# A change to a kernel

A Trainium2 kernel in raw Bass. Each change is traced through the code before it is run; then its result is given, and at the end why.

## The inputs

From the reference program:

~~~python
D_MODEL = 1024
BATCH = 1
SEQ = 256
DEPTH = 1
N_HEADS = 8
QK_NOPE_DIM = 64
QK_ROPE_DIM = 32
V_HEAD_DIM = 64
Q_LORA_RANK = 256
KV_LORA_RANK = 256
ROPE_THETA = 10000.0
ATTN_WIDTH = N_HEADS * V_HEAD_DIM
Q_BLOCK = 128
FOURIER_GROUPS = 8
FOURIER_GROUP_DIM = 64
FOURIER_WIDTH = FOURIER_GROUPS * FOURIER_GROUP_DIM
N_BRANCHES = 2
N_EXPERT_GROUPS = 4
EXPERTS_PER_GROUP = 8
N_EXPERTS = N_EXPERT_GROUPS * EXPERTS_PER_GROUP
TOP_K_INNER = 2
D_EXPERT = 256
N_ADA = 6
EPS = 1e-6
IN_SIZES = (Q_LORA_RANK, KV_LORA_RANK, QK_ROPE_DIM, FOURIER_WIDTH, N_BRANCHES * D_MODEL)
IN_SPLITS = tuple(int(v) for v in np.cumsum(IN_SIZES)[:-1])
IN_COLS = int(sum(IN_SIZES))
DEPTH_2 = 2
GRID_W = 64
CTX_LEN = 256
HEAD_DIM = 64
NA_HEADS = D_MODEL // 2 // HEAD_DIM
NA_WIN_ROWS = 8
NA_WIN_COLS = 16
DIFF_HEAD_DIM = 64
DIFF_V_DIM = 2 * DIFF_HEAD_DIM
DIFF_HEADS = D_MODEL // 2 // DIFF_V_DIM
NA_WIDTH = NA_HEADS * HEAD_DIM
DIFF_QK_WIDTH = DIFF_HEADS * 2 * DIFF_HEAD_DIM
N_MOD = 9
def setup_inputs(seed=0):
    out = dict(first_inputs(seed))
    for name, value in second_inputs(seed + 1).items():
        if name != "x":
            out[name + "_2"] = value
    return out
def setup_inputs(seed=0):
    import zlib
    import numpy as np
    out = dict(_drawn_inputs(seed))
    spreads = {}
    factors = {'g_norm_mix': 8.0,
     'g_q_lat': 8.0,
     'g_kv_lat': 8.0,
     'b_gates': 8.0,
     'g_norm_ffn': 2.821,
     'b_router_group': 6.133,
     'b_router_expert': 8.0,
     'na_rpb_2': 6.134}
    for name, (base, spread) in spreads.items():
        noise = np.random.default_rng([zlib.crc32(name.encode()), seed]).standard_normal(out[name].shape)
        drawn = base * np.exp(spread * noise) if base else spread * noise
        out[name] = __import__('jax').numpy.asarray(drawn.astype(out[name].dtype))
    for name, factor in factors.items():
        out[name] = (out[name] * factor).astype(out[name].dtype)
    return out
~~~

## The kernel

This version passes the check below. Parts that the changes do not touch are left out, as marked.

~~~python
import concourse.bass as bass
from concourse import mybir
from contextlib import ExitStack
import numpy as np
P = 128
D = 1024
KD = D // P
S = 256
TB = S // P
EPS = 1e-6
H1, NOPE, ROPE, VD = 8, 64, 32, 64
QKD = NOPE + ROPE
LORA = 256
KL = LORA // P
NG, NE8 = 4, 8
NEXP = NG * NE8
FU = 256
# ... lines 18 to 24 left out
PAGE = 2048
SLOTS = 3
UNIT_PAGES = 3
MSLOTS = 2
ADA, FIN, MOD0, MOD1 = 0, 48, 64, 136
NMOD = 208
_o = 0
VCOL = {}
for _n, _w in (("g_mix", 8), ("g_ffn", 8), ("g_fin1", 8), ("norm_g", 48), ("g_fin2", 8), ("b_gates", 16),
               ("conv_w", 24), ("g_q", 2), ("g_kv", 2), ("c", 24), ("subln", 1)):
    VCOL[_n] = _o
    _o += _w
NVEC = _o
PAGE_AT, _n = {}, 0
for _name, _c in (("win_q", 1), ("win_kv", 1), ("win_f", 2), ("win_g", 8), ("uq", 1), ("uk", 1),
                  ("uv", 1), ("br", 4), ("wout", 4), ("moe", NEXP * UNIT_PAGES), ("ctx_ff", FF_UNITS * UNIT_PAGES),
                  ("ff00", FF_UNITS * UNIT_PAGES), ("proj_a", 6), ("proj_b", 6), ("aout", 4),
                  ("ff01", FF_UNITS * UNIT_PAGES), ("ff10", FF_UNITS * UNIT_PAGES), ("cin", 12), ("cout", 4),
                  ("ff11", FF_UNITS * UNIT_PAGES)):
# ... lines 44 to 49 stand in the diff
    MOD_AT[_name] = _n
    _n += _c
# ... lines 52 to 56 left out
def build(nc, pages, mpages, acts, vecs, mbias, small):
# ... lines 58 to 60 left out
    with ctx:
# ... lines 62 to 64 left out
        def sem(name):
            if name not in sems:
                sems[name] = ctx.enter_context(nc.semaphore(name))
            return sems[name]
        raw = sb("raw", [P, SLOTS, PAGE])
# ... lines 70 to 73 left out
        HT = sb("HT", [P, KD, S])
        CT = sb("CT", [P, KD, S])
        YH = sb("YH", [P, KD, S], f32r)
        YL = sb("YL", [P, KD, S], f32r)
        YCH = sb("YCH", [P, KD, S], f32r)
        YCL = sb("YCL", [P, KD, S], f32r)
        XR = sb("XR", [P, KD, S])
        RT = sb("RT", [P, 2 * S])
        NA_ = sb("NA_", [P, KD])
        HG = sb("HG", [P, KD])
        MODT = sb("MODT", [P, NMOD, 2])
        MB = sb("MB", [P, NMOD, 2])
        V = sb("V", [P, NVEC])
# ... lines 87 to 93 left out
        IDENT = sb("IDENT", [P, P])
        ROTB = sb("ROTB", [P, P])
        WRT = sb("WRT", [P, KD, NG + NEXP])
# ... lines 97 to 102 left out
        WKR = CTf[:, 1280:1536].rearrange("p (k n) -> p k n", k=KD)
# ... lines 104 to 108 left out
        ST = sb("ST", [P, 32])
        R = sb("R", [P, 11008])
        def reg(off, *dims, parts=P):
            n = int(np.prod(dims))
            v = R[0:parts, off:off + n]
            names = "abcd"[:len(dims)]
            if len(dims) == 1:
                return v
# ... lines 117 to 122 stand in the diff
        AK = reg(4864, 2, S, parts=QKD)
        U2 = reg(4096, TB, 2, 512)
# ... lines 125 to 133 left out
        RW = reg(4096, 8, 80)
# ... lines 135 to 153 left out
        ACC, GU, MODB, MISC = (0, 1, 2, 3), (4, 5), 6, 7
        slot = [sem(f"page_in_{i}") for i in range(SLOTS)]
# ... lines 156 to 158 left out
        s_page = sem("page_used")
        s_macc = sem("mod_summed")
        s_modp = sem("mod_product")
        s_tile = sem("tile_done")
        s_fa = sem("act_read_tile")
# ... lines 164 to 167 left out
        s_mx = sem("mod_step")
        s_mk, s_msk = sem("mask_product"), sem("mask_copied")
        s_silu = sem("silu_done")
# ... lines 171 to 176 stand in the diff
        done = [0]
        def tile(name, n, banks, reader, page=None, own=None, free=None):
            for i in range(n):
                ends = page(i) if callable(page) else None if page is None else page + i
                if own is not None:
                    ready = own
                elif ends is None:
                    done[0] += 1
                    ready = (s_tile, done[0])
                else:
                    ready = (s_page, ends + 1)
# ... lines 188 to 195 left out
        PA = PAGE_AT
        def sums(name, page):
            tile(name, 4, ACC, "dve", page=lambda i: page if i == 3 else None)
        tile("ss0", 1, (MISC,), "act")
        tile("q", 1, (0,), "act", PA["win_q"])
# ... lines 201 to 215 stand in the diff
            if 2 <= h < H1 + 2:
                tile(f"pt{h - 2}", 1, ((2, 5)[h % 2],), None, free=lambda i, h=h: (sem("pt1"), h - 1))
            if h >= 3 and (h - 3) % 2 == 0:
# ... lines 219 to 228 stand in the diff
        tile("ss2", 1, (MODB,), "act")
        sums("acc_moe", PA["moe"] + NEXP * UNIT_PAGES - 1)
# ... lines 231 to 282 left out
        prev_free, last = {}, {}
# ... lines 284 to 289 left out
        def opened(pe, name, i=0):
            if prev_free[name, i] is not None:
                pe.wait_ge(*prev_free[name, i])
            return bank(name, i)
        def filled(eng, name, i=0):
            eng.wait_ge(*tiles[name, i][1])
            return bank(name, i)
        OPERANDS = {"y": (YH, YL), "yc": (YCH, YCL)}
        NORMS = [
# ... lines 299 to 308 left out
            (HT, "y", "norm_g", 40, MOD1 + 56, MOD1 + 48, 0),
            (HT, None, "g_fin2", 0, None, None, 0),
# ... lines 311 to 316 stand in the diff
        MID_NORM = {"ctx_ff": ((1, "ss3"), (3, "ss4")), "ff00": ((2, "ss5"),), "ff01": (), "ff10": ()}
        PASSES, _u = {}, 0
        for name, n, src, routed, acc, parts in (
                ("moe", NEXP, "y", True, "acc_moe", ((1, (0,)), (MOE_ADA - 1, (0,)), (MOE_CTX - MOE_ADA, (1, 2)),
                                                     (NEXP - MOE_CTX, (1, 2)))),
                ("ctx_ff", FF_UNITS, "yc", False, "acc_ctx", ((1, (1,)), (2, (1,)), (FF_UNITS - 4, (1,)), (1, (1,)))),
                ("ff00", FF_UNITS, "y", False, "acc_00", ((1, (1,)), (1, (1,)), (FF_UNITS - 2, (1,)))),
                ("ff01", FF_UNITS, "y", False, "acc_01", ((2, (1,)), (FF_UNITS - 2, (1,)))),
# ... lines 325 to 345 left out
        def _(sp):
# ... lines 347 to 353 stand in the diff
                sp.dma_start(mraw[:, m % MSLOTS, :], mpages[i * 2 + m]).then_inc(mslot[m % MSLOTS], 16)
            for m in range(MOD_AT["gates"]):
                mod_page(m)
                if m == MOD_AT["gates"] - 3:
# ... lines 358 to 371 stand in the diff
                        page(p)
                    mod_page(MOD_AT["mixer"])
# ... lines 374 to 398 left out
        def _(pe):
# ... lines 400 to 408 left out
            def arrived(p, i=0):
                pe.wait_ge(s_lo, i * 2 * UNIT_PAGES + (p + 1))
                return WH[:, p % SLOTS, :], WL[:, p % SLOTS, :]
            def shaped(pair, pattern, **sizes):
                return [x.rearrange(pattern, **sizes) for x in pair]
            def mod_product(m, i=0, nv=1):
                pe.wait_ge(s_macc, i * 2 + (m + 1))
                if m:
                    pe.wait_ge(s_modev, i * 2 + m)
                for b in range(2):
                    for vi in range(nv):
                        last = mm(PS[MODB][:, S + 2 * b + vi:S + 2 * b + vi + 1], MACC[:, m % 2, vi, b * P:(b + 1) * P],
                                  ONES[:, 0:1], start=True, stop=True, skip_group_check=True)
                last.then_inc(s_modp, 1)
            def norm_chunk(n, c):
                ps = opened(pe, f"ss{n}") if c == 0 else bank(f"ss{n}")
                pe.wait_ge(s_sq, NCH * n + c + 1)
                for k in (2 * c, 2 * c + 1):
                    last = mm(ps[:, 0:S], ONES[:], XR[:, k, :], start=(k == 0), stop=(k == KD - 1), skip_group_check=True)
                if c == NCH - 1:
                    last.then_inc(s_tile, 1)
            def norm(n):
                for c in range(NCH):
                    norm_chunk(n, c)
# ... lines 433 to 445 stand in the diff
                return last
            def linear(p, ps, x, ready=None, k_tiles=KD, wcol=FU, off=0, inc=True):
                w = shaped([a[:, 0:k_tiles * wcol] for a in arrived(p)], "p (k n) -> p k n", k=k_tiles)
                for b in range(2):
                    c = off + b * P
                    for k in range(k_tiles):
                        if ready is not None and b == 0:
                            ready(k)
                        last = mm3(ps[:, b * S:(b + 1) * S], [a[:, k, c:c + P] for a in w], [a[:, k, :] for a in x],
                                   k == 0, k == k_tiles - 1)
                if inc:
                    last.then_inc(s_page, 1)
                return last
            Y, YC = (YH, YL), (YCH, YCL)
            def ff_pass(name, norm_of, between=()):
                p0, u0, n, src, routed, acc, parts = PASSES[name]
# ... lines 462 to 464 left out
                for b in GU:
                    rel = last_read[b]
                    if rel is not None:
# ... lines 468 to 491 stand in the diff
                        else:
                            for at_unit, ss in MID_NORM[name]:
                                if u >= at_unit:
                                    pe.wait_ge(*tiles[ss, 0][2])
# ... lines 496 to 523 left out
            pe.wait_ge(sem("ones"), 1)
# ... lines 525 to 553 stand in the diff
                    for k in range(KL):
# ... lines 555 to 564 stand in the diff
                    for k in range(KL):
# ... lines 566 to 582 stand in the diff
            for t in range(5):
# ... lines 584 to 590 stand in the diff
                    pe.wait_ge(sem("rope1"), 1)
# ... lines 592 to 594 left out
                last.then_inc(s_tile, 1)
            def turn1(h):
# ... lines 597 to 602 left out
                last.then_inc(s_tile, 1)
# ... lines 604 to 622 left out
            pe.wait_ge(s_fd, tiles["f", 1][2][1])
            for t in range(4):
                tb, fp = t // 2, t % 2
                ps = opened(pe, "fd", t)
                for q in range(2):
# ... lines 628 to 633 stand in the diff
                for q in range(2):
                    ft = 2 * t + q
                    for c in range(4):
# ... lines 637 to 669 stand in the diff
                pe.wait_ge(*tiles["ss2", 0][2])
            ff_pass("moe", 1, (lambda: None, lambda: None, context_norm))
            def mid_norm(name, u, n):
                pe.wait_ge(s_modev, MOD_AT[name] + u - 1)
# ... lines 674 to 677 left out
            linear(PA["proj_a"], opened(pe, "kac0"), YC, inc=False, ready=lambda k: y_ready(5, k)).then_inc(s_tile, 1)
            norm(6)
            linear(PA["proj_a"] + 1, opened(pe, "kac1"), YC, inc=False).then_inc(s_tile, 1)
# ... lines 681 to 686 left out
            def values(nm, base):
                for q in range(2):
                    w = shaped(arrived(base + q), "p (k n) -> p k n", k=KD)
                    for c, x in ((0, Y), (1, YC)):
                        ps = opened(pe, f"{nm}{q}", c)
                        for t in range(TB):
                            for k in range(KD):
                                last = mm3x(ps[:, t * S:(t + 1) * S], [a[:, k, t * P:(t + 1) * P] for a in x],
                                            [a[:, k, :] for a in w], k == 0, k == KD - 1)
                    last.then_inc(s_page, 1)
# ... lines 697 to 802 left out
        def _(act):
            f = nc.scalar.activation
            chain = [0]
            def link(ins):
                chain[0] += 1
                ins.then_inc(s_ac, 1)
                act.wait_ge(s_ac, chain[0])
            def free(ins, name, i=0):
                assert tiles[name, i][2][0] is s_fa or tiles[name, i][2][0] == s_fa
                ins.then_inc(s_fa, 1)
# ... lines 813 to 815 left out
            def norm_squares(n, source=None, page=None):
                src = NORMS[n][0]
                if n:
                    act.wait_ge(s_yf, KD * n)
                    act.wait_ge(s_y, KD * SPLITS[n])
                for c in range(NCH):
                    if source is not None:
                        act.wait_ge(s_fd, tiles[source, c][2][1])
                    f(XR[:, 2 * c:2 * c + 2, :], src[:, 2 * c:2 * c + 2, :], ACT.Square).then_inc(s_sq, 1)
                    if page is not None and c < NCH - 1:
                        after(page + c)
            def norm_result(n):
                src, dst, _, _, sc, sh, vi = NORMS[n]
                ps = filled(act, f"ss{n}")
# ... lines 830 to 846 stand in the diff
                act.wait_ge(slot[p % SLOTS], i * (2 * UNIT_PAGES // SLOTS * 16) + 16 * (p // SLOTS + 1))
                f(WH[:, p % SLOTS, :], raw[:, p % SLOTS, :], ACT.Copy).then_inc(s_hi, 1)
            at = [0]
            def after(p):
                while at[0] <= min(p + SLOTS, NPAGES - 1):
                    split(at[0])
                    at[0] += 1
            def ff_pass(name, between=()):
                p0, u0, n, src, routed, acc, parts = PASSES[name]
# ... lines 856 to 875 stand in the diff
                act.dma_start(dst, src).then_inc(sem(s_in), 16)
# ... lines 877 to 879 left out
            for dst, src, s_in in ((POSI, small["pos"].partition_broadcast(QKD), "in_small"),
# ... lines 881 to 888 left out
                act.dma_start(dst, src).then_inc(sem(s_in), 16)
# ... lines 890 to 902 left out
            act.wait_ge(s_fa, tiles["kv", 0][2][1])
            act.wait_ge(s_y, KD)
            f(XR[:, 0:4, :], QL, ACT.Square).then_inc(sem("lat_sq"), 1)
# ... lines 906 to 909 left out
            act.wait_ge(sem("lam_dot"), 1)
# ... lines 911 to 930 stand in the diff
                for qb in range(TB):
# ... lines 932 to 937 left out
            for h in range(H1 + 2):
                if h < H1:
# ... lines 940 to 962 stand in the diff
            ff_pass("ff00", (lambda: None, lambda: norm_result(5)))
            norm_squares(6, "acc_00")
            for dst, src in ((BT0, small["bt"][:, 0:BTN]), (BT1, small["bt"][:, BTN:]), (CSB, small["csb"]),
                             (ROTB[:], small["rotb"])):
                act.dma_start(dst, src).then_inc(sem("in_mid"), 16)
            def two(ps):
                return ps[:, :].rearrange("p (a t) -> p a t", a=2)
# ... lines 970 to 1050 left out
        def _(dve):
            v = nc.vector
            chain = [0]
            def link(ins):
                chain[0] += 1
                ins.then_inc(s_dc, 1)
                dve.wait_ge(s_dc, chain[0])
            def free(ins, name, i=0):
                assert tiles[name, i][2][0] == s_fd
                ins.then_inc(s_fd, 1)
            def vec(name, k, n=1):
                return V[:, VCOL[name] + k:VCOL[name] + k + n]
            def two(ps):
                return ps[:, :].rearrange("p (a t) -> p a t", a=2)
            def mod_sum(m, vectors, i=0):
                w = mraw[:, m % 2, :].rearrange("p (k n) -> p k n", k=KD)
                dve.wait_ge(mslot[m % 2], i * 16 + 16 * (m // 2 + 1))
                if m:
                    dve.wait_ge(s_macc, i * 2 + m)
                for k in range(KD):
                    if k:
                        dve.wait_ge(s_mx, i * 2 * (KD - 1) + ((KD - 1) * m + k))
                    for slot_v, vi in enumerate(vectors):
                        part, c = PS[MISC][:, slot_v * FU:(slot_v + 1) * FU], CA[:, k, vi:vi + 1]
                        out = MACC[:, m % 2, slot_v, :] if k == KD - 1 else part
                        if k == 0:
                            last = v.tensor_scalar(out, w[:, k, :], c, None, ALU.mult)
                        else:
                            last = v.scalar_tensor_tensor(out=out, in0=w[:, k, :], scalar=c, in1=part,
                                                          op0=ALU.mult, op1=ALU.add)
                    last.then_inc(s_mx if k < KD - 1 else s_macc, 1)
# ... lines 1082 to 1087 left out
            def mod_step(m, vectors=(1,), i=0):
                mod_sum(m, vectors, i)
                mod_take(m - 1, i, len(vectors))
            def norm(n):
                src, dst, gname, goff, sc, sh, vi = NORMS[n]
                if n:
                    dve.wait_ge(s_yf, KD * n)
                if sc is None:
                    v.tensor_copy(NA_[:], vec(gname, goff, KD)).then_inc(sem("norm_gain"), 1)
# ... lines 1097 to 1099 left out
                        .then_inc(sem("norm_gain"), 1)
                dve.wait_ge(sem("norm_gain"), n + 1)
# ... lines 1102 to 1117 stand in the diff
                                               op0=ALU.mult, op1=ALU.mult).then_inc(s_xr, 1)
                    if k >= 2 and dst in OPERANDS:
                        q = k - 2
                        hi, lo = OPERANDS[dst]
                        dve.wait_ge(s_yf, KD * n + q + 1)
                        v.scalar_tensor_tensor(out=lo[:, q, :], in0=XR[:, q, :], scalar=MODT[:, sh + q, vi:vi + 1],
                                               in1=hi[:, q, :].bitcast(f32), op0=ALU.add, op1=ALU.subtract)\
                            .then_inc(s_y, 1)
            def split(x, pair, k):
                link(v.tensor_copy(pair[0][:, k, :], x))
                return v.tensor_tensor(pair[1][:, k, :], x, pair[0][:, k, :].bitcast(f32), ALU.subtract)
            def residual(name, coef):
                dst, col = coef
# ... lines 1131 to 1142 left out
            def ff_pass(name, between=()):
                p0, u0, n, src, routed, acc, parts = PASSES[name]
# ... lines 1145 to 1212 left out
            for part in parts:
                link(v.scalar_tensor_tensor(out=ANG, in0=AK, scalar=-part, in1=ANG, op0=ALU.mult, op1=ALU.add))
# ... lines 1215 to 1223 stand in the diff
                for t in range(2 * half, 2 * half + 2):
                    g = vec("g_q", t) if t < KL else vec("g_kv", t - KL)
                    last = v.scalar_tensor_tensor(out=QL[:, t, :], in0=QL[:, t, :], scalar=g,
                                                  in1=RT[:, half * S:(half + 1) * S], op0=ALU.mult, op1=ALU.mult)
# ... lines 1228 to 1247 stand in the diff
            link(v.tensor_scalar(LAMT[:, 4:5], LAMT[:, 4:5], LAM_INIT, None, ALU.add))
            filled(dve, "rot", 4)
            dve.wait_ge(sem("csa"), 1)
            link(v.tensor_tensor(QK, QK, CSA[:, 0:1, :].broadcast_to([QKD, 9, S]), ALU.mult))
            for t in range(5):
                w = 2 if t < 4 else 1
                ps = bank("rot", t)[0:QKD, 0:w * S].rearrange("p (a t) -> p a t", a=w)
                tmp = XR[0:QKD, 0:w, :]
# ... lines 1256 to 1262 stand in the diff
                c = 4 * (h % 2)
                v.tensor_reduce(ST[:, c:c + 2], two(ps), AX.X, ALU.max, negate=True).then_inc(sem("mx1"), 1)
# ... lines 1265 to 1271 left out
            for h in range(H1 + 4):
                if h < H1:
                    max1(h)
                if 1 <= h <= H1:
                    norm1(h - 1)
# ... lines 1277 to 1283 stand in the diff
                tb, fp = t // 2, t % 2
# ... lines 1285 to 1306 stand in the diff
            LG = RW[:, 0, 0:2 * 36].rearrange("p (t n) -> p t n", t=TB)
            def rw(i, *dims, off=0):
# ... lines 1309 to 1320 left out
            dve.wait_ge(*tiles["rt", 0][2])
# ... lines 1322 to 1331 left out
            v.tensor_tensor(oh, eq, over(gs, NG), ALU.is_equal).then_inc(sem("rt_gd"), 1)
            dve.wait_ge(sem("rt_gd"), 1)
# ... lines 1334 to 1352 left out
            v.tensor_tensor(RW[:, 1, 8:10], m2, m1, ALU.subtract).then_inc(sem("rt_d2"), 1)
            dve.wait_ge(sem("rt_exp"), 1)
# ... lines 1355 to 1371 left out
            last.then_inc(sem("comb"), 1)
            free(v.tensor_copy(COMBT, filled(dve, "ct")[0:NEXP, 0:S]), "ct")
            dve.wait_ge(*tiles["ct", 0][2])
# ... lines 1375 to 1490 left out
                split(BV[:, k, :], OPERANDS["yc"], k).then_inc(sem("bv_done"), 1)
# ... lines 1492 to 1516 left out
    def put(name, x, at=0, width=PAGE):
# ... lines 1518 to 1535 left out
    moe = np.concatenate([_ff_pages(a["w_expert_gate"][0, e], a["w_expert_up"][0, e], a["w_expert_down"][0, e])
                          for e in range(NEXP)])
# ... lines 1538 to 1554 left out
    acts = np.stack([tokens(a["x"]), tokens(a["ctx_2"])])
# ... lines 1556 to 1615 left out
~~~

## The check

Each version is built for the chip and then run in the instruction-level simulator with its race detector on. The run must end, and the outputs must be finite and agree with the reference within bounds. A version can fail by a data race, a semaphore race, a deadlock, NaN or inf, wrong values, a read of memory that it has not written, or a refusal by the build. The simulator fills memory that was never written with NaN and refuses most reads of bytes that still belong to an earlier tile.

## Change 1, to the kernel above

~~~diff
--- before.py
+++ after.py
@@ -44,6 +44,12 @@
     PAGE_AT[_name] = _n
     _n += _c
 NPAGES = _n
+G_AT = (4, 5, 6, 10, 11, 12, 13, 14)
+UP_AT = {"uq": 7, "uk": 8, "uv": 9}
+BR_AT = 15
+MIX_ORDER = {**{at: PAGE_AT["win_g"] + q for q, at in enumerate(G_AT)}, **{UP_AT[_k]: PAGE_AT[_k] for _k in UP_AT},
+             **{BR_AT + 2 * (_q % 2) + _q // 2: PAGE_AT["br"] + _q for _q in range(4)}}
+assert sorted(MIX_ORDER) == sorted(MIX_ORDER.values()) == list(range(PAGE_AT["win_g"], PAGE_AT["wout"]))
 MOD_AT, _n = {}, 0
 for _name, _c in (("first", 8), ("gates", 13), ("moe", NEXP), ("ctx_ff", FF_UNITS), ("ff00", FF_UNITS),
                   ("mixer", 1), ("ff01", FF_UNITS), ("ff10", FF_UNITS), ("cin", 6)):
@@ -117,6 +123,7 @@
             return v.rearrange(f"p ({' '.join(names)}) -> p {' '.join(names)}",
                                **{names[i]: dims[i] for i in range(1, len(dims))})
         G = reg(0, 16, S)
+        XS = reg(0, KD, S)
         QK = reg(4096, 9, S, parts=QKD)
         POSI = reg(4096, S, parts=QKD).bitcast(i32)
         ANG = reg(4352, 2, S, parts=QKD)
@@ -171,6 +178,7 @@
         s_sq = sem("norm_squares")
         s_rt, s_ri, s_xr, s_yf, s_y = (sem("norm_root"), sem("norm_coef"), sem("norm_scaled"), sem("norm_result"),
                                          sem("norm_split"))
+        s_xs = sem("norm_plain")
         s_ac, s_dc = sem("act_chain"), sem("dve_chain")
         tiles, order = {}, []
         freed = {"act": 0, "dve": 0}
@@ -201,15 +209,18 @@
         tile("kv", 1, (1,), "act", PA["win_kv"])
         tile("kr", 1, (2,), "act")
         tile("f", 2, (3, 4), "dve", PA["win_f"])
-        tile("sslat", 1, (MISC,), "act")
-        tile("g", 8, (0, 1, 2, 3), "act", PA["win_g"])
+        tile("sslat", 1, (5,), "act")
+        for q in range(3):
+            tile(f"g{q}", 1, (q,), "act", G_AT[q])
         for h in range(4):
-            tile(f"qh{h}", 1, ((4, 5)[h % 2],), "act", page=PA["uq"] if h == 3 else None)
+            tile(f"qh{h}", 1, ((4, 5)[h % 2],), "act", page=UP_AT["uq"] if h == 3 else None)
         for h in range(2):
-            tile(f"kh{h}", 1, ((4, 5)[h % 2],), "dve", page=PA["uk"] if h == 1 else None)
+            tile(f"kh{h}", 1, ((4, 5)[h % 2],), "dve", page=UP_AT["uk"] if h == 1 else None)
         tile("v0", 1, (0,), "dve")
-        tile("v1", 1, (1,), "dve", PA["uv"])
+        tile("v1", 1, (1,), "dve", UP_AT["uv"])
         tile("rot", 5, (2, 3, 4, 5, 0), "dve")
+        for q in range(3, 6):
+            tile(f"g{q}", 1, ((1, MISC)[(q - 3) % 2],), "act", G_AT[q])
         for h in range(H1 + 3):
             if h < H1:
                 tile(f"s{h}", 1, ((0, 1)[h % 2],), None, free=lambda i, h=h: (sem("exp1"), h + 1))
@@ -219,10 +230,15 @@
                 tile(f"o{(h - 3) // 2}", 1, ((3, 7)[((h - 3) // 2) % 2],), "dve",
                      own=(sem("o1_done"), (h - 3) // 2 + 1))
         tile("fd", 4, (4, 5), "dve")
+        tile("g6", 1, (2,), "act", G_AT[6])
         tile("fs", 2, (0, 1), "dve")
-        tile("bra", 4, (2, 3), "dve", page=lambda i: PA["br"] + i // 2)
-        tile("brf", 4, (4, 5), "dve", page=lambda i: PA["br"] + 2 + i // 2)
-        tile("wout", 4, (0, 1), "dve", PA["wout"])
+        tile("g7", 1, (5,), "act", G_AT[7])
+        for half in range(2):
+            for kind in range(2):
+                for q in (2 * half, 2 * half + 1):
+                    tile(f"br{'af'[kind]}{q}", 1, ((2, 3), (4, 5))[kind][q % 2:q % 2 + 1], "dve",
+                         page=BR_AT + 2 * half + kind if q % 2 else None)
+        tile("wout", 4, (0, 1, 2, 3), "dve", PA["wout"])
         tile("ss1", 1, (MISC,), "act")
         tile("rt", 1, (0,), "dve")
         tile("ct", 1, (1,), "dve")
@@ -311,6 +327,7 @@
         ]
         NCH = 4
         PLAIN = (0, 1)
+        FIRST_OF = {"moe": 1, "ctx_ff": 2, "ff00": 4, "ff01": 7, "ff10": 8, "ff11": 10}
         TAIL = {"ff01": 8, "ff10": 9, "ff11": 11}
         SPLITS = [sum(1 for x in NORMS[:n] if x[1] in OPERANDS) for n in range(len(NORMS) + 1)]
         N_SMALL, N_MID = 12, 4
@@ -347,7 +364,8 @@
             def page(p, i=0):
                 if p >= SLOTS:
                     sp.wait_ge(s_lo, i * 2 * UNIT_PAGES + (p + 1 - SLOTS))
-                sp.dma_start(raw[:, p % SLOTS, :], pages[i * 2 * UNIT_PAGES + p]).then_inc(slot[p % SLOTS], 16)
+                src = MIX_ORDER[p] if p in MIX_ORDER and isinstance(i, int) else i * 2 * UNIT_PAGES + p
+                sp.dma_start(raw[:, p % SLOTS, :], pages[src]).then_inc(slot[p % SLOTS], 16)
             def mod_page(m, i=0):
                 if m >= MSLOTS:
                     sp.wait_ge(s_macc, i * 2 + (m + 1 - MSLOTS))
@@ -358,14 +376,12 @@
                     page(0)
             for p in range(1, SLOTS):
                 page(p)
-            for p in range(SLOTS, PA["win_g"]):
+            MODS_BEHIND = {4: (8, 9), 6: (10,), 7: (11,), 8: (12,), 9: (13,), 11: (14,), 12: (15,), 15: (16,), 18: (17,),
+                           19: (18,), 20: (19,), 21: (20,)}
+            for p in range(SLOTS, PA["moe"]):
                 page(p)
-            m = MOD_AT["gates"]
-            for p in range(PA["win_g"], PA["moe"]):
-                page(p)
-                if m < MOD_AT["moe"]:
+                for m in MODS_BEHIND.get(p, ()):
                     mod_page(m)
-                    m += 1
             for name in ("moe", "ctx_ff", "ff00", "mixer", "ff01", "ff10", "cin", "ff11"):
                 if name == "mixer":
                     for p in range(PA["proj_a"], PA["ff01"]):
@@ -433,13 +449,15 @@
             def y_ready(n, k=KD - 1):
                 pe.wait_ge(s_y, KD * SPLITS[n] + k + 1)
             def first_page(n, ps, x, w):
+                return tile_page(ps, x, w, lambda k: pe.wait_ge(s_yf, KD * n + k + 1), lambda k: y_ready(n, k))
+            def tile_page(ps, x, w, high, low):
                 for k in range(KD):
-                    pe.wait_ge(s_yf, KD * n + k + 1)
+                    high(k)
                     for h in range(2):
                         o = ps[:, h * S:(h + 1) * S]
                         mm(o, w(0, k, h), x[0][:, k, :], start=(k == 0 and h == 0), stop=False, skip_group_check=True)
                         mm(o, w(1, k, h), x[0][:, k, :], start=False, stop=False, skip_group_check=True)
-                    y_ready(n, k)
+                    low(k)
                     for h in range(2):
                         last = mm(ps[:, h * S:(h + 1) * S], w(0, k, h), x[1][:, k, :], start=False, stop=(k == KD - 1),
                                   skip_group_check=True)
@@ -468,24 +486,29 @@
                         pe.wait_ge(*rel)
                 def unit(u, i, vectors):
                     p, U = p0 + UNIT_PAGES * u, u0 + u
-                    if routed:
+                    def mask_product():
                         pe.wait_ge(sem("cmask"), i * 2 + (u + 1))
                         pe.wait_ge(s_modev, i * 2 + (MOD_AT[name] + u - 1))
                         mm(PS[MODB][:, 0:S], ONES[0:NEXP, :], CMASK[:, u % 2, :], start=True, stop=True,
                            skip_group_check=True).then_inc(s_mk, 1)
+                    if routed and u:
+                        mask_product()
                     for j in range(2):
                         w = shaped(arrived(p + j, i), "p (k g n) -> p k g n", k=KD, g=2)
                         pe.wait_ge(s_hid, i * 4 + (2 * U + j + 1))
-                        if u == 0 and j == 0 and norm_of not in PLAIN:
+                        if u == 0 and j == 0:
                             first_page(norm_of, PS[GU[j]], x, lambda a, k, g: w[a][:, k, g, :]).then_inc(s_page, 1)
+                            if routed:
+                                routing()
                             continue
                         for g in range(2):
                             for k in range(KD):
-                                if u == 0 and j == 0 and g == 0:
-                                    y_ready(norm_of, k)
                                 last = mm3(PS[GU[j]][:, g * S:(g + 1) * S], [a[:, k, g, :] for a in w],
                                            [a[:, k, :] for a in x], k == 0, k == KD - 1)
                         last.then_inc(s_page, 1)
+                    if routed and u == 0:
+                        weights()
+                        mask_product()
                     if vectors:
                         if routed:
                             pe.wait_ge(s_msk, i * 2 + (u + 1))
@@ -525,29 +548,34 @@
             for m in range(MOD_AT["gates"]):
                 mod_product(m)
             norm(0)
-            linear(PA["win_q"], opened(pe, "q"), Y, ready=lambda k: y_ready(0, k))
+            w = shaped(arrived(PA["win_q"]), "p (k n) -> p k n", k=KD)
+            first_page(0, opened(pe, "q"), Y, lambda a, k, h: w[a][:, k, h * P:(h + 1) * P]).then_inc(s_page, 1)
             linear(PA["win_kv"], opened(pe, "kv"), Y)
             pe.wait_ge(sem("in_small"), 16 * N_SMALL)
-            pe.wait_ge(s_yf, KD)
+            pe.wait_ge(s_xs, KD)
             ps = opened(pe, "kr")
             for k in range(KD):
-                last = mm(ps[NOPE:QKD, 0:S], WKR[:, k, :], XR[:, k, :], start=(k == 0), stop=(k == KD - 1))
+                last = mm(ps[NOPE:QKD, 0:S], WKR[:, k, :], XS[:, k, :], start=(k == 0), stop=(k == KD - 1))
             last.then_inc(s_tile, 1)
-            for q in range(2):
-                linear(PA["win_f"] + q, opened(pe, "f", q), Y)
+            mod_product(8)
+            linear(PA["win_f"], opened(pe, "f", 0), Y)
+            mod_product(9)
+            linear(PA["win_f"] + 1, opened(pe, "f", 1), Y)
+            mod_product(10)
             ps = opened(pe, "sslat")
             pe.wait_ge(sem("lat_sq"), 1)
             for t in range(2):
                 for k in range(KL):
                     last = mm(ps[:, t * S:(t + 1) * S], ONES[:], XR[:, t * KL + k, :], start=(k == 0), stop=(k == KL - 1))
             last.then_inc(s_tile, 1)
-            m = MOD_AT["gates"]
-            for q in range(8):
-                linear(PA["win_g"] + q, opened(pe, "g", q), Y)
-                mod_product(m)
-                m += 1
+            def gate(q):
+                linear(G_AT[q], opened(pe, f"g{q}"), Y)
+            gate(0)
+            mod_product(11)
+            gate(1)
+            gate(2)
             pe.wait_ge(sem("lat_n"), 1)
-            w = shaped([a[:, 0:KL * H1 * QKD] for a in arrived(PA["uq"])], "p (k h n) -> p k h n", k=KL, h=H1)
+            w = shaped([a[:, 0:KL * H1 * QKD] for a in arrived(UP_AT["uq"])], "p (k h n) -> p k h n", k=KL, h=H1)
             for t in range(4):
                 ps = opened(pe, f"qh{t}")
                 for hh in range(2):
@@ -555,10 +583,9 @@
                         last = mm3(ps[0:QKD, hh * S:(hh + 1) * S], [a[:, k, 2 * t + hh, :] for a in w],
                                    [a[:, k, :] for a in YC], k == 0, k == KL - 1)
                 last.then_inc(s_tile if t < 3 else s_page, 1)
-            mod_product(m)
-            m += 1
+            mod_product(12)
             pe.wait_ge(sem("lat_n"), 2)
-            w = shaped([a[:, 0:KL * H1 * NOPE] for a in arrived(PA["uk"])], "p (k h n) -> p k h n", k=KL, h=H1 // 2)
+            w = shaped([a[:, 0:KL * H1 * NOPE] for a in arrived(UP_AT["uk"])], "p (k h n) -> p k h n", k=KL, h=H1 // 2)
             for t in range(2):
                 ps = opened(pe, f"kh{t}")
                 for hh in range(2):
@@ -566,17 +593,14 @@
                         last = mm3(ps[:, hh * S:(hh + 1) * S], [a[:, k, 2 * t + hh, :] for a in w],
                                    [a[:, KL + k, :] for a in YC], k == 0, k == KL - 1)
                 last.then_inc(s_tile if t < 1 else s_page, 1)
-            mod_product(m)
-            m += 1
-            w = shaped([a[:, 0:KL * H1 * VD] for a in arrived(PA["uv"])], "p (k n) -> p k n", k=KL)
+            mod_product(13)
+            w = shaped([a[:, 0:KL * H1 * VD] for a in arrived(UP_AT["uv"])], "p (k n) -> p k n", k=KL)
             for t in range(TB):
                 ps = opened(pe, f"v{t}")
                 for k in range(KL):
                     last = mm3x(ps[:, :], [a[:, KL + k, t * P:(t + 1) * P] for a in YC], [a[:, k, :] for a in w],
                                 k == 0, k == KL - 1)
                 last.then_inc(s_tile if t < TB - 1 else s_page, 1)
-            mod_product(m)
-            m += 1
             pe.wait_ge(s_fa, tiles["qh3", 0][2][1])
             pe.wait_ge(sem("kr_zero"), 1)
             QKf = QK.rearrange("p h t -> p (h t)")
@@ -584,7 +608,10 @@
                 n = 512 if t < 4 else S
                 ps = opened(pe, "rot", t)
                 mm(ps[0:QKD, 0:n], ROTA[:], QKf[:, t * 512:t * 512 + n], start=True, stop=True).then_inc(s_tile, 1)
-            mod_product(m)
+            gate(3)
+            mod_product(14)
+            gate(4)
+            gate(5)
             def scores1(h):
                 ps = opened(pe, f"s{h}")
                 if h == 0:
@@ -628,6 +655,7 @@
                     last = mm(ps[:, q * S:(q + 1) * S], FT[:, 2 * fp + q, tb * P:(tb + 1) * P],
                               DFTD[:].rearrange("p c n -> p (c n)"), start=True, stop=True)
                 last.then_inc(s_tile, 1)
+            gate(6)
             pe.wait_ge(s_fd, tiles["fd", 3][2][1])
             for t in range(2):
                 ps = opened(pe, "fs", t)
@@ -637,33 +665,44 @@
                         last = mm(ps[:, q * S:(q + 1) * S], U2[:, c // 2, c % 2, ft * P:(ft + 1) * P],
                                   DFTS[:, c // 2, c % 2, :], start=(c == 0), stop=(c == 3))
                 last.then_inc(s_tile, 1)
-            for t, (nm, x) in enumerate((("bra", [a[:, 0:4, :] for a in Y]), ("brf", [a[:, 4:8, :] for a in Y]))):
-                if t == 0:
-                    pe.wait_ge(sem("at_done"), 4)
-                else:
-                    pe.wait_ge(sem("fo_done"), 2)
-                for q in range(4):
-                    ps = opened(pe, nm, q)
-                    linear(PA["br"] + 2 * t + q // 2, ps, x, k_tiles=4, wcol=512, off=(q % 2) * S, inc=(q % 2 == 1))
+            gate(7)
+            mod_product(15)
+            for half in range(2):
+                for kind, x in ((0, [a[:, 0:4, :] for a in YC]), (1, [a[:, 4:8, :] for a in YC])):
+                    if half == 0:
+                        pe.wait_ge(*((sem("at_done"), 4), (sem("fo_done"), 2))[kind])
+                    for q in (2 * half, 2 * half + 1):
+                        ps = opened(pe, f"br{'af'[kind]}{q}")
+                        last = linear(BR_AT + 2 * half + kind, ps, x, k_tiles=4, wcol=512, off=(q % 2) * S, inc=(q % 2 == 1))
+                        if q % 2 == 0:
+                            last.then_inc(s_tile, 1)
+                mod_product(16 + half)
             for q in range(4):
                 ps = opened(pe, "wout", q)
-                linear(PA["wout"] + q, ps, YC,
-                       ready=(lambda k: pe.wait_ge(sem("merged"), k // 2 + 1)) if q == 0 else None)
-                if q:
+                if q == 0:
+                    w = shaped(arrived(PA["wout"]), "p (k n) -> p k n", k=KD)
+                    tile_page(ps, Y, lambda a, k, h: w[a][:, k, h * P:(h + 1) * P],
+                              lambda k: pe.wait_ge(sem("merged"), k // 2 + 1), lambda k: None).then_inc(s_page, 1)
+                else:
+                    linear(PA["wout"] + q, ps, Y)
                     norm_chunk(1, q - 1)
+                if q < 2:
+                    mod_product(18 + q)
             norm_chunk(1, NCH - 1)
-            pe.wait_ge(s_yf, 2 * KD)
-            ps = opened(pe, "rt")
-            for t in range(TB):
-                for k in range(KD):
-                    last = mm(ps[:, t * 64:t * 64 + NG + NEXP], XR[:, k, t * P:(t + 1) * P], WRT[:, k, :],
-                              start=(k == 0), stop=(k == KD - 1))
-            last.then_inc(s_tile, 1)
-            ps = opened(pe, "ct")
-            pe.wait_ge(sem("comb"), 1)
-            for t in range(TB):
-                last = nc.tensor.transpose(ps[0:NEXP, t * P:(t + 1) * P], RW[:, 7, t * NEXP:(t + 1) * NEXP], IDENT[:])
-            last.then_inc(s_tile, 1)
+            def routing():
+                pe.wait_ge(s_xs, 2 * KD)
+                ps = opened(pe, "rt")
+                for t in range(TB):
+                    for k in range(KD):
+                        last = mm(ps[:, t * 64:t * 64 + NG + NEXP], XS[:, k, t * P:(t + 1) * P], WRT[:, k, :],
+                                  start=(k == 0), stop=(k == KD - 1))
+                last.then_inc(s_tile, 1)
+            def weights():
+                ps = opened(pe, "ct")
+                pe.wait_ge(sem("comb"), 1)
+                for t in range(TB):
+                    last = nc.tensor.transpose(ps[0:NEXP, t * P:(t + 1) * P], RW[:, 7, t * NEXP:(t + 1) * NEXP], IDENT[:])
+                last.then_inc(s_tile, 1)
             def context_norm():
                 pe.wait_ge(s_modev, MOD_AT["moe"] + MOE_CTX - 1)
                 norm(2)
@@ -830,17 +869,12 @@
                 free(f(RT[:, 0:S], ps[:, 0:S], ACT.Sqrt, bias=EPSC[:, 0:1], scale=1.0 / D), f"ss{n}")
                 if sh is None:
                     return
-                out = HT if dst == "h" else XR if n in PLAIN else OPERANDS[dst][0]
+                out = HT if dst == "h" else OPERANDS[dst][0]
                 for k in range(KD):
+                    act.wait_ge(s_xr, KD * n + k + 1)
+                    f(out[:, k, :], XR[:, k, :], ACT.Identity, bias=MODT[:, sh + k, vi:vi + 1]).then_inc(s_yf, 1)
                     if n in PLAIN:
-                        if k % 2 == 0:
-                            act.wait_ge(s_xr, KD * n + k + 2)
-                        last = f(out[:, k, :], XR[:, k, :], ACT.Identity, scale=NA_[:, k:k + 1],
-                                 bias=MODT[:, sh + k, vi:vi + 1])
-                    else:
-                        act.wait_ge(s_xr, KD * n + k + 1)
-                        last = f(out[:, k, :], XR[:, k, :], ACT.Identity, bias=MODT[:, sh + k, vi:vi + 1])
-                    last.then_inc(s_yf, 1)
+                        f(XS[:, k, :], XR[:, k, :], ACT.Identity, bias=MODT[:, sh + k, vi:vi + 1]).then_inc(s_xs, 1)
             def split(p, i=0):
                 if p >= SLOTS:
                     act.wait_ge(s_page, i * 2 * UNIT_PAGES + (p + 1 - SLOTS))
@@ -856,20 +890,29 @@
                 assert at[0] == p0 + SLOTS
                 def unit(u, i, vectors):
                     p = p0 + UNIT_PAGES * u
-                    if routed:
+                    def mask_copy():
                         act.wait_ge(s_mk, i * 2 + (u + 1))
                         if u or not isinstance(i, int):
                             act.wait_ge(s_hid, i * 4 + (2 * (u0 + u) + 2))
                         f(MSK[:], PS[MODB][:, 0:S], ACT.Copy).then_inc(s_msk, 1)
+                    if routed and u:
+                        mask_copy()
                     for j in range(2):
                         act.wait_ge(s_page, i * 2 * UNIT_PAGES + (p + j + 1))
                         f(SIL[:, j, :], PS[GU[j]][:, 0:S], ACT.Silu).then_inc(s_silu, 1)
                         if p + j + SLOTS < NPAGES:
                             split(p + j + SLOTS, i)
+                        if routed and u == 0:
+                            (routing_exp, mask_copy)[j]()
                     if p + 2 + SLOTS < NPAGES and not (u == n - 1 and name in TAIL):
                         split(p + 2 + SLOTS, i)
                 units(act, parts, unit, between)
                 at[0] = p0 + UNIT_PAGES * n + SLOTS - (1 if name in TAIL else 0)
+            def routing_exp():
+                act.wait_ge(sem("rt_gd"), 1)
+                link(f(RW[:, 1, 0:8], RW[:, 1, 0:8], ACT.Exp))
+                act.wait_ge(sem("rt_d2"), 1)
+                f(RW[:, 1, 8:10], RW[:, 1, 8:10], ACT.Exp).then_inc(sem("rt_exp"), 1)
             def soft_exp(out, ps, bias, total):
                 return f(out, ps, ACT.Exp, bias=bias, accum_out=total)
             for dst, src, s_in in ((V[:], vecs, "in_vecs"), (HT[:], acts[0], "in_x"), (MB[:], mbias, "in_mb")):
@@ -911,20 +954,23 @@
             f(LAMT[:, 2:4], LAMT[:, 0:2], ACT.Exp).then_inc(sem("lam_exp"), 1)
             act.wait_ge(sem("ang"), 1)
             f(CSA, ANG, ACT.Sin).then_inc(sem("csa"), 1)
-            for q in range(8):
-                ps = filled(act, "g", q)
-                for b in range(2):
-                    j = 2 * q + b
-                    last = f(G[:, j, :], ps[:, b * S:(b + 1) * S], ACT.Sigmoid,
-                             bias=V[:, VCOL["b_gates"] + j:VCOL["b_gates"] + j + 1])
-                free(last, "g", q)
-                after(PA["win_g"] + q)
+            def gates(qs):
+                for q in qs:
+                    ps = filled(act, f"g{q}")
+                    for b in range(2):
+                        j = 2 * q + b
+                        last = f(G[:, j, :], ps[:, b * S:(b + 1) * S], ACT.Sigmoid,
+                                 bias=V[:, VCOL["b_gates"] + j:VCOL["b_gates"] + j + 1])
+                    free(last, f"g{q}")
+                    after(G_AT[q])
+            gates((0, 1, 2))
             for t in range(4):
                 ps = filled(act, f"qh{t}")
                 free(f(QK[:, 2 * t:2 * t + 2, :], ps[0:QKD, :].rearrange("p (a t) -> p a t", a=2), ACT.Copy,
                        scale=float(QKD) ** -0.5), f"qh{t}")
             for name in ("uq", "uk", "uv"):
-                after(PA[name])
+                after(UP_AT[name])
+            gates((3, 4, 5))
             def exp1(h):
                 act.wait_ge(sem("mx1"), h + 1)
                 ps = bank(f"s{h}")
@@ -940,23 +986,21 @@
                     exp1(h)
                 if h >= 2:
                     copy1(h - 2)
+            gates((6, 7))
             for q in range(4):
-                after(PA["br"] + q)
+                after(BR_AT + q)
             norm(1, "wout", PA["wout"])
             after(PA["wout"] + 3)
-            act.wait_ge(sem("rt_gd"), 1)
-            link(f(RW[:, 1, 0:8], RW[:, 1, 0:8], ACT.Exp))
-            act.wait_ge(sem("rt_d2"), 1)
-            f(RW[:, 1, 8:10], RW[:, 1, 8:10], ACT.Exp).then_inc(sem("rt_exp"), 1)
-            act.wait_ge(sem("comb"), 1)
-            act.dma_start(CT[:], acts[1]).then_inc(sem("in_ctx"), 16)
+            def context_in():
+                act.wait_ge(sem("comb"), 1)
+                act.dma_start(CT[:], acts[1]).then_inc(sem("in_ctx"), 16)
             def context_squares():
                 act.wait_ge(sem("in_ctx"), 16)
                 norm_squares(2)
             def state_norm():
                 norm_result(3)
                 norm_squares(4)
-            ff_pass("moe", (lambda: None, context_squares, lambda: norm_result(2)))
+            ff_pass("moe", (context_in, context_squares, lambda: norm_result(2)))
             norm_squares(3, "acc_moe")
             ff_pass("ctx_ff", (state_norm, lambda: norm_result(4)))
             norm_squares(5, "acc_ctx")
@@ -1102,16 +1146,6 @@
                 dve.wait_ge(*tiles[f"ss{n}", 0][2])
                 v.reciprocal(RT[:, 0:S], RT[:, 0:S]).then_inc(s_ri, 1)
                 dve.wait_ge(s_ri, n + 1)
-                if n in PLAIN:
-                    for c in range(NCH + 2):
-                        if c < NCH:
-                            v.tensor_tensor(XR[:, 2 * c:2 * c + 2, :], src[:, 2 * c:2 * c + 2, :],
-                                            RT[:, 0:S].unsqueeze(1).broadcast_to([P, 2, S]), ALU.mult).then_inc(s_xr, 2)
-                        if c >= 2:
-                            dve.wait_ge(s_yf, KD * n + 2 * c - 2)
-                            k = slice(2 * c - 4, 2 * c - 2)
-                            split(XR[:, k, :], OPERANDS[dst], k).then_inc(s_y, 2)
-                    return
                 for k in range(KD + 2):
                     if k < KD:
                         v.scalar_tensor_tensor(out=XR[:, k, :], in0=src[:, k, :], scalar=NA_[:, k:k + 1], in1=RT[:, 0:S],
@@ -1215,9 +1249,13 @@
             link(v.tensor_scalar(ANG[:, 0, :], ANG[:, 0, :], float(np.pi / 2), None, ALU.add))
             PI = float(np.nextafter(np.float32(np.pi), np.float32(0)))
             v.tensor_scalar(ANG, ANG, PI, -PI, ALU.min, ALU.max).then_inc(sem("ang"), 1)
+            mod_sum(8, (0,))
+            mod_step(9, (0,))
             for q in range(2):
                 free(v.tensor_copy(FT[:, 2 * q:2 * q + 2, :], two(filled(dve, "f", q))), "f", q)
             v.memset(QK[0:NOPE, 8, :], 0.0).then_inc(sem("kr_zero"), 1)
+            mod_step(10, (0,))
+            mod_step(11, (0,))
             dve.wait_ge(*tiles["sslat", 0][2])
             link(v.reciprocal(RT[:], RT[:]))
             for half in range(2):
@@ -1228,20 +1266,17 @@
                 link(last)
                 k = slice(2 * half, 2 * half + 2)
                 split(QL[:, k, :], OPERANDS["yc"], k).then_inc(sem("lat_n"), 1)
-            m = MOD_AT["gates"]
-            mod_sum(m, (0,))
-            for m in range(m + 1, m + 10):
-                mod_step(m, (0,))
+            mod_step(12, (0,))
+            mod_step(13, (0,))
             for t in range(2):
                 ps = filled(dve, f"kh{t}")
                 for odd in range(2):
                     last = v.tensor_copy(KH[0:NOPE, 4 * t + odd:4 * t + 4:2, :],
                                          ps[odd * NOPE:(odd + 1) * NOPE, :].rearrange("p (a t) -> p a t", a=2))
                 free(last, f"kh{t}")
-            mod_step(m + 1, (0,))
+            mod_step(14, (0,))
             for t in range(TB):
                 free(v.tensor_copy(V1[:, t, :], filled(dve, f"v{t}")[:, :]), f"v{t}")
-            mod_step(m + 2, (0,))
             link(v.tensor_scalar(LAMT[:, 5:6], vec("subln", 0), 1.0 - LAM_INIT, None, ALU.mult))
             dve.wait_ge(sem("lam_exp"), 1)
             link(v.tensor_tensor(LAMT[:, 4:5], LAMT[:, 2:3], LAMT[:, 3:4], ALU.subtract))
@@ -1256,7 +1291,6 @@
                 link(v.tensor_tensor(tmp, ps, CSA[:, 1:2, :].broadcast_to([QKD, w, S]), ALU.mult))
                 free(v.tensor_tensor(QK[:, 2 * t:2 * t + w, :], QK[:, 2 * t:2 * t + w, :], tmp, ALU.add), "rot", t)
                 dve.wait_ge(*tiles["rot", t][2])
-            mod_step(MOD_AT["moe"] - 1, (0,))
             v.tensor_copy(KH[NOPE:QKD, :, :], QK[NOPE:QKD, 8:9, :].broadcast_to([ROPE, H1, S])).then_inc(sem("rope1"), 1)
             def max1(h):
                 ps = filled(dve, f"s{h}")
@@ -1277,7 +1311,7 @@
                 if h >= 4:
                     if (h - 4) % 2 == 1:
                         pr = (h - 4) // 2
-                        free(split(filled(dve, f"o{pr}")[:, 0:S], OPERANDS["y"], pr), f"o{pr}")
+                        free(split(filled(dve, f"o{pr}")[:, 0:S], OPERANDS["yc"], pr), f"o{pr}")
             dve.wait_ge(s_fd, tiles["o3", 0][2][1])
             v.memset(ST[:, 31:32], 0.0).then_inc(sem("at_done"), 4)
             for t in range(4):
@@ -1285,22 +1319,30 @@
                 ps = filled(dve, "fd", t)
                 free(v.tensor_copy(U2[:, tb, :, fp * S:(fp + 1) * S].rearrange("p c (q n) -> p q c n", q=2),
                                    ps[:, :].rearrange("p (q c n) -> p q c n", q=2, c=2)), "fd", t)
+            mod_step(15, (0,))
             for t in range(2):
-                free(split(two(filled(dve, "fs", t)), OPERANDS["y"], slice(4 + 2 * t, 6 + 2 * t)), "fs", t)
+                free(split(two(filled(dve, "fs", t)), OPERANDS["yc"], slice(4 + 2 * t, 6 + 2 * t)), "fs", t)
             dve.wait_ge(*tiles["fs", 1][2])
             v.memset(ST[:, 30:31], 0.0).then_inc(sem("fo_done"), 2)
-            dve.wait_ge(s_fa, tiles["g", 7][2][1])
-            for q in range(4):
-                ps = filled(dve, "bra", q)
-                free(v.tensor_tensor(G[:, 2 * q:2 * q + 2, :], two(ps), G[:, 2 * q:2 * q + 2, :], ALU.mult), "bra", q)
-            for q in range(4):
-                ps = filled(dve, "brf", q)
-                free(v.tensor_tensor(G[:, 8 + 2 * q:10 + 2 * q, :], two(ps), G[:, 8 + 2 * q:10 + 2 * q, :], ALU.mult), "brf", q)
-            for q in range(4):
-                dve.wait_ge(*tiles["brf", q][2])
-                k = slice(2 * q, 2 * q + 2)
-                link(v.tensor_tensor(G[:, k, :], G[:, k, :], G[:, 8 + 2 * q:10 + 2 * q, :], ALU.add))
-                split(G[:, k, :], OPERANDS["yc"], k).then_inc(sem("merged"), 1)
+            mod_step(16, (0,))
+            dve.wait_ge(s_fa, tiles["g7", 0][2][1])
+            hi, lo = OPERANDS["y"]
+            for half in range(2):
+                for q in (2 * half, 2 * half + 1):
+                    ps, k = filled(dve, f"bra{q}"), slice(2 * q, 2 * q + 2)
+                    free(v.tensor_tensor(G[:, k, :], two(ps), G[:, k, :], ALU.mult), f"bra{q}")
+                for q in (2 * half, 2 * half + 1):
+                    ps, k = filled(dve, f"brf{q}"), slice(2 * q, 2 * q + 2)
+                    link(v.tensor_tensor(two(ps), two(ps), G[:, 8 + 2 * q:10 + 2 * q, :], ALU.mult))
+                    link(v.tensor_tensor(two(ps), two(ps), G[:, k, :], ALU.add))
+                    link(v.tensor_copy(hi[:, k, :], two(ps)))
+                    v.tensor_tensor(lo[:, k, :], two(ps), hi[:, k, :].bitcast(f32), ALU.subtract).then_inc(sem("merged"), 1)
+                    dve.wait_ge(sem("merged"), q + 1)
+                    free(v.memset(ST[:, 29:30], 0.0), f"brf{q}")
+                if half == 0:
+                    mod_step(17, (0,))
+            for m in (18, 19, 20):
+                mod_step(m, (0,))
             dve.wait_ge(s_modev, MOD_AT["moe"] - 1)
             residual("wout", (HT, modcol(ADA + 16)))
             norm(1)
~~~

### Trace

1. The diff, in order.
 - Page tables: `G_AT`, `UP_AT`, `BR_AT`, `MIX_ORDER` reorder the pages between `win_g` and `wout`.
 - `XS = reg(0, KD, S)` lies on words 0..2047 of R, the same bytes as `G[:, 0:8]`. Semaphore `s_xs` is new.
 - Tile table: `sslat` goes to bank 5. The `g` tiles go to banks 0, 1, 2, then 1, 7, 1, then 2 and 5. `bra`/`brf` interleave by half, and `wout` takes banks 0..3.
 - SP: `page` reads through `MIX_ORDER`, and `MODS_BEHIND` places mod pages 8..20.
 - PE: `first_page`/`tile_page`, `kr` from `XS`, mod products 8..19 moved, `gate(q)` spread out, the Y and YC pairs swapped, `wout` with norm chunks and products 18 and 19, routing moved into the first moe unit.
 - ACT: plain norms write Y high and XS, gates come in three calls, the routing exponentials move into moe.
 - DVE: the plain norm branch is removed, the mod steps are respread, the branch merge is done in PSUM, and `mod_step` 18, 19, 20 stand before `residual("wout", ...)`.

2. Page order. From `PAGE_AT`, win_q=0, win_kv=1, win_f=2..3, win_g=4..11, uq=12, uk=13, uv=14, br=15..18, wout=19..22, moe=23. Keys of `MIX_ORDER` are {4,5,6,10..14}, {7,8,9} and {15,17,16,18}, so 4..18. The values are 4..11, 12..14 and 15..18, the same set, and the assert holds. Position 16 fetches br page 2, which is `brf` for q 0 and 1, and PE uses `BR_AT + 2 * half + kind` = 16 for it. The maps agree.

3. XS over G. `kr` reads XS after `s_xs >= 8`. The first G write is ACT's sigmoid after `filled(act, "g0")`. That tile's matmuls follow `kr` on PE, and MATMULs complete in program order according to the Trainium skill's TensorE page. The XS bytes are therefore finished with before the sigmoid writes them. In norm 1, `G[:, 0:8]` was last read by DVE before `merged` reached 4, which precedes the residual and so the norm. No clash.

4. Bank 7 between mod sums and tiles. `mod_sum(14)` must be out of bank 7 before g4 writes it. PE runs `mod_product(14)`, waiting `s_macc >= 15`, before `gate(4)`, and that increment is on the last k of sum 14. The next use is o1, then o3, then DVE's own `mod_sum(15)` after `dve.wait_ge(s_fd, tiles["o3", 0][2][1])`. Both directions are ordered. Moving `sslat` to bank 5 keeps it clear of sums 8..11.

5. Merge operands. `v.tensor_tensor(two(ps), two(ps), G[...])` has one PSUM input and an fp32 output, which is legal for VectorE. Each step is chained by `link`, and the low half is awaited by `merged >= q + 1` before the bank is released. Writing `hi` of Y needs the gates finished reading Y: `brf0` is filled by PE matmuls issued after `gate(7)`. Closed.

6. Mod chain from 8. The wait in `mod_product(m)` is `s_macc >= m + 1` and `s_modev >= m`, so `s_modev` reaches m+1 once the product m has been taken. `mod_step(m)` is sum m, then take m-1.
 - First trips: DVE sum 8, sum 9, take 8. PE puts product 8 before `f0`, product 9 before `f1`, product 10 before `sslat`. DVE's step 10 (take 9) and step 11 (take 10) stand before its `sslat` wait, and product 10 precedes `sslat` on PE. No cycle.
 - Middle: step 12 takes 11, which PE issues after `gate(0)` and before waiting `lat_n`. Step 13 sums 13 and takes 12; product 12 follows `qh3`, whose `lat_n` came earlier on DVE. Step 14 takes 13, issued after `kh1`. Product 14 needs `s_macc` 15, given by step 14. Fine.
 - Step 15 sums 15 and takes 14; PE has product 14 after `gate(3)`. Product 15 precedes the branches, and step 16 takes it. Product 16 follows half 0 and step 17 takes it. Product 17 follows half 1 and step 18 takes it. Fine so far.

7. Last trips. The PE loop is:
 - q=0: `tile_page` for wout 0, then `mod_product(18)`.
 - q=1: `linear(PA["wout"] + 1, ps, Y)`, then `norm_chunk(1, 0)`, then `mod_product(19)`.
 DVE runs `for m in (18, 19, 20): mod_step(m, (0,))`, then `dve.wait_ge(s_modev, MOD_AT["moe"] - 1)`, then `residual("wout", ...)`. Here `MOD_AT["moe"]` = 8 + 13 = 21, so the wait is for 20. Step 19 takes 18, whose product exists. Step 20 takes 19. Can product 19 be issued by then?

8. `norm_chunk(1, 0)` does `pe.wait_ge(s_sq, NCH * n + c + 1)`, which is 5. Norm 0 gave 4. The fifth increment is the first Square of `norm_squares(1, "wout", ...)`, and ACT guards it with `act.wait_ge(s_fd, tiles[source, c][2][1])`, the release of wout tile 0. Its reader is "dve". The release counts follow tile order, so it needs a DVE increment after brf3's, and that can only come from `residual("wout", ...)`. The body of ACT's `norm` is left out, but the Squares of norm 1 need the residual's result in any case.

9. The wait chain is then:
 - PE stands at `s_sq >= 5`, before product 19.
 - ACT stands at `s_fd` for wout 0.
 - DVE stands before the residual, at take 19 or, at the latest, at `s_modev >= 20`, which needs product 19 taken.
 - Product 19 is behind PE's wait.
 Does another product 19 exist on PE? The printed calls from 8 on are 8, 9, 10, 11, 12, 13, 14, 15, 16+half (16, 17) and 18+q (18, 19): one only. `mod_take` is left out, but product 19's own requirement `s_modev >= 19` fixes the count, so 20 cannot be reached by take 18. In the old code the last product, `mod_product(m)` with m=19, followed `rot`, long before wout. The cycle is new.

10. Could PE pass by reordering? The TensorE queue only pulls LDWEIGHTS ahead; MATMULs keep program order, and the wait stands on PE's stream. SP does not help either: mod page 20 behind page 21 is reachable, since `s_lo >= 19` needs only page 18 split. The cycle does not depend on timing.

11. Remaining places. In moe's first unit, `routing()` waits `s_xs >= 16`, and ACT writes XS after each `s_yf` activation. `weights()` waits `comb`, which needs `rt_exp`. ACT's `routing_exp` comes after the first Silu, which waits only on page 0 of the unit, already signalled before `routing()`. `context_in` waits `comb` in a `between` slot whose placement is left out. None of this is reached.

12. Weighing. No race appeared ahead of wout in the printed lines. The three-engine cycle of PE at norm chunk 0, ACT at wout's release and DVE at mod take 19 holds on every schedule. The forecast is that the run stops in the wout stage with instructions waiting on each other.

Verdict before the run: it deadlocks (chance of passing: 3 in 100).

### Result

The version deadlocked.

~~~text
DeadlockException: Deadlock detected!
simulate(): machine quiescent with 16 timeline(s) still parked — deadlock:
  Core 0: ACT waits for DVE, DVE waits for PE, PE waits for ACT.
  The program has branches, so an instruction said to be still to come may never run.
  Core 0: ACT is stuck at I-11078 (Activation, kernel.py:863): dve_read_tile (Sem112) is 29 and must be >= 30. DVE I-13059 (TensorScalarPtr, kernel.py:1169) would add 1, but comes 3 instructions after I-13055, where DVE is stuck; 65 more instructions would add to it.
  Core 0: DVE is stuck at I-13055 (TensorTensor, kernel.py:1130): mod_product (Sem109) is 19 and must be >= 20. PE I-2298 (Matmult, kernel.py:436) would add 1, but comes 4 instructions after I-2293, where PE is stuck; 38 more instructions would add to it.
  Core 0: PE is stuck at I-2293 (Matmult, kernel.py:443): norm_squares (Sem120) is 4 and must be >= 5. ACT I-11078 (Activation, kernel.py:863) would add 1, but ACT is stuck at it; 43 more instructions would add to it.
  Core 0: PL is
~~~

## Trying a fix

Steps 7 to 9 hold. `mod_product` 19 of 20 is DVE's take 19, `norm_squares` 4 of 5 is PE in `norm_chunk(1, 0)`, and `dve_read_tile` 29 of 30 is ACT waiting for wout 0. Product 19 must precede that chunk.

~~~diff
--- before.py
+++ after.py
@@ -686,7 +686,8 @@
                 else:
                     linear(PA["wout"] + q, ps, Y)
-                    norm_chunk(1, q - 1)
                 if q < 2:
                     mod_product(18 + q)
+                if q:
+                    norm_chunk(1, q - 1)
             norm_chunk(1, NCH - 1)
             def routing():
~~~

Product 19 now needs only sum 19 and take 18, both in DVE's step 19, which needs product 18. Step 20 can then take 19 and the residual releases wout 0. Bank 7 stays safe because sum 20 precedes the residual that `s_sq` 5 follows. No semaphore count changes. The risk is a second fault in the moved routing or the first moe unit, which the first run never reached and whose lines are partly left out. Chance of passing: 84 in 100.

The patched version passed the check.

The passing run confirms that the cycle is gone and that the moe stage after it completes; the patched version was not run on a chip. The patch cures the fault. It gives up no part of the change. The first chunk of norm 1 now also stands behind product 19, but its `s_sq` wait already depended on that product through the residual. No other printed place needs the same mend.

## Why change 1 failed

The deciding rule comes from the code: a wait can end only if its increment does not itself depend on work queued behind that wait. The Trainium skill's page on debugging hangs lists unsatisfiable semaphore waits as a cause of kernel hangs, so a chip would hang too (not run). Before the change, the wout loop on PE issued no product, so nothing that DVE needed before it released wout tile 0 stood behind PE's wait for the first squares of norm 1.

The trace in hindsight. The forecast was right, and steps 7 to 9 decided it. Step 8 rested on ACT's left-out `norm` body and on the left-out end of `residual`; steps 6 and 9 rested on the left-out `mod_take`. The first run bears these out: ACT is stuck at a wait for a DVE release, and DVE stands at the earlier of the two places that step 9 allowed. Step 11's reading of the moe stage was first reached by the patched version, which passed.

To carry over. When side work such as a product for another engine is spread into a loop, check that it stands in its queue ahead of any wait whose increment depends on that other engine having consumed it.
